# A change to a kernel

A Trainium2 kernel in raw Bass. Each change is traced through the code before it is run; then its result is given, and at the end why.

## The inputs

From the reference program:

~~~python
D_MODEL = 1024
BATCH = 1
SEQ = 256
DEPTH = 2
CHUNK = 64
N_MIXERS = 2
N_CONV_LAYERS = (DEPTH + 1) // 2
N_MLA_LAYERS = DEPTH // 2
D_FF = 2816
FFN_RES_WEIGHT = 0.5
CONV_WIDTH = 31
N_HEADS = 8
QK_NOPE = 128
QK_ROPE = 64
V_HEAD = 128
Q_LORA = 512
KV_LORA = 256
ROPE_THETA = 10000.0
Q_BLOCK = 128
RMS_EPS = 1e-6
POS_OFFSET_MAX = 65536
DEPTH_2 = 1
GRID_W = 64
CTX_LEN = 256
HG_HEADS = 4
HG_DK = 128
HG_DV = 128
HG_KEY = HG_HEADS * HG_DK
HG_VAL = HG_HEADS * HG_DV
HG_CHUNK = 64
ATT_HEADS = 8
ATT_KV_HEADS = 2
ATT_HEAD_DIM = 64
ATT_GROUPS = ATT_HEADS // ATT_KV_HEADS
ATT_Q = ATT_HEADS * ATT_HEAD_DIM
ATT_KV = ATT_KV_HEADS * ATT_HEAD_DIM
ROPE_AXIS_DIM = ATT_HEAD_DIM // 2
N_EXPERTS = 16
EC_CAPACITY_FACTOR = 2
EXPERT_FF = 1024
IN_SPLITS = (HG_KEY, HG_KEY, HG_KEY, HG_VAL, HG_VAL, ATT_Q, ATT_KV, ATT_KV, D_MODEL, D_MODEL)
IN_COLS = 3 * HG_KEY + 2 * HG_VAL + ATT_Q + 2 * ATT_KV + 2 * D_MODEL
N_MOD = 6
NORM_EPS = 1e-6
_drawn_inputs = setup_inputs
def setup_inputs(seed=0):
    out = dict(first_inputs(seed))
    for name, value in second_inputs(seed + 1).items():
        if name != "x":
            out[name + "_2"] = value
    return out
def setup_inputs(seed=0):
    import zlib
    import numpy as np
    out = dict(_drawn_inputs(seed))
    spreads = {}
    factors = {'ffn_norm1': 4.048,
     'mix_norm': 3.57,
     'ffn_norm2': 4.658,
     'conv_norm': 3.602,
     'mla_q_norm': 8.0,
     'mla_kv_norm': 8.0,
     'ctx_2': 4.542,
     'b_mod_2': 3.941,
     'norm2_g_2': 3.02,
     'hg_norm_g_2': 4.694,
     'q_norm_g_2': 8.0,
     'k_norm_g_2': 8.0}
    for name, (base, spread) in spreads.items():
        noise = np.random.default_rng([zlib.crc32(name.encode()), seed]).standard_normal(out[name].shape)
        drawn = base * np.exp(spread * noise) if base else spread * noise
        out[name] = __import__('jax').numpy.asarray(drawn.astype(out[name].dtype))
    for name, factor in factors.items():
        out[name] = (out[name] * factor).astype(out[name].dtype)
    return out
~~~

## The kernel

This version passes the check below. Parts that the changes do not touch are left out, as marked.

~~~python
from contextlib import ExitStack
import numpy as np
import concourse.bass as bass
from concourse import mybir
F32 = mybir.dt.float32
F32R = mybir.dt.float32r
I32 = mybir.dt.int32
U8 = mybir.dt.uint8
BF16 = mybir.dt.bfloat16
ALU = mybir.AluOpType
ACT = mybir.ActivationFunctionType
AX_X = mybir.AxisListType.X
P = 128
D = 1024
KD = D // P
T = 256
TT = T // P
FF = 2816
EPS = 1e-6
SLOTS = 6
# ... lines 21 to 33 left out
EXPERTS, CAP, EFF = 16, 32, 1024
# ... lines 35 to 37 left out
STREAM = [("ffn0", 33), ("pw1", 8), ("mod", 24), ("pw2", 4), ("ffn1", 33), ("ffn2", 33), ("mla_a", 4), ("uq", 4),
          ("ukv", 2), ("mla_o", 4), ("ffn3", 33), ("w_in", 21), ("branch", 4), ("w_out", 4), ("experts", 12 * EXPERTS)]
FIRST = {}
_at = 0
for _name, _n in STREAM:
    FIRST[_name] = _at
# ... lines 44 to 64 left out
def constant_table():
    p = np.arange(P)
    parts = {
        "ident": np.eye(P),
# ... lines 69 to 90 left out
    parts["iota"] = np.tile(np.arange(1, CAP + 1), (P, 1))
# ... lines 92 to 112 left out
def build(nc, x, positions, ffn_norm1, ffn1_w1, ffn1_w3, ffn1_w2, mix_norm, ffn_norm2, ffn2_w1, ffn2_w3, ffn2_w2,
# ... lines 114 to 125 left out
    with ExitStack() as ctx:
# ... lines 127 to 129 left out
        def sem(name):
            if name not in sems:
                sems[name] = ctx.enter_context(nc.semaphore(name))
            return sems[name]
        ps = ctx.enter_context(nc.psum_tensor("banks", [P, 8, 512], F32))
        def banks(first, n):
            return ps[:, first:first + n, :].rearrange("p b c -> p (b c)")
        ring = sb("ring", [P, SLOTS, SLOT])
        h = sb("h", [P, KD, T])
        xn = sb("xn", [P, KD, 2 * T])
# ... lines 140 to 150 left out
        tok = sb("tok", [P, TT, D])
# ... lines 152 to 154 left out
        router = sb("router", [P, KD, EXPERTS])
# ... lines 156 to 166 left out
        def split_tensor(name, shape, first):
            return nc.alloc_sbuf_tensor_at(name, shape, F32R, offset=arena_at + 4 * first)
# ... lines 169 to 174 left out
        ident, ones = const("ident"), const("ones")
        class Region:
            def __init__(self):
                self.at = 0
            def take(self, *shape, rows=P):
                n = int(np.prod(shape))
                view = arena[0:rows, self.at:self.at + n]
                self.at += n
                assert self.at <= ARENA, self.at
                names = [f"d{i}" for i in range(len(shape))]
                if len(shape) > 1:
                    sizes = dict(zip(names, shape))
                    view = view.rearrange(f"p ({' '.join(names)}) -> p {' '.join(names)}", **sizes)
                return view
        r0 = Region()
        rows_a, rows_b, rows_dw = r0.take(P, rows=N_ROWS_A), r0.take(P, rows=N_ROWS_B), r0.take(D, rows=CONV_W)
        mask_in = r0.take(len(LEVELS) + 1, P).bitcast(I32)
        r1 = Region()
        PAD = CONV_W - 1
        conv_in, conv_acc, glu_sig = r1.take(KD, PAD + T), r1.take(KD, T), r1.take(2, 2 * T)
        cond_pad, mod_rows = r1.take(KD, 32), r1.take(2, 512)
        assert max(r0.at, r1.at) <= LOW
        r2 = Region()
        latent, latent_n = r2.take(6, T), r2.take(6, T)
        q_nope, k_nope = r2.take(MLA_HEADS, T), r2.take(MLA_HEADS, T)
        rope_in, rope_a, rope_b = r2.take(5, T), r2.take(5, T), r2.take(5, T)
        v_tok, o_mla = r2.take(TT, MLA_HEADS, VH), r2.take(MLA_HEADS, T)
        mla_p, mla_pt = r2.take(2, 384), r2.take(2, 3, P)
        cos_t, sin_t, ang, turns, pos_f = (r2.take(T) for _ in range(5))
        r3 = Region()
        hg_q = r3.take(HG_HEADS, T)
        key_f, key_b = r3.take(HG_HEADS, 2 * T), r3.take(HG_HEADS, 2 * T)
        log_f, log_b = r3.take(HG_HEADS, 2 * T), r3.take(HG_HEADS, 2 * T)
        hg_v = r3.take(4, 512)
        att_q, att_k = r3.take(4, T), r3.take(ATT_KV, 2 * T)
        att_v = r3.take(4, P)
        gate_a, gate_b = r3.take(KD, T), r3.take(KD, T)
        pre_x, pre_c = r3.take(2, HG_HEADS, T + 1), r3.take(2, HG_HEADS, T + 1)
        hg_gate = silu_gate[:, :, :].rearrange("p a (b t) -> p (a b) t", t=T)
        state0 = hidden[:, :, :, :].rearrange("p a b t -> p (a b t)").rearrange("p (d h v) -> p d h v", d=2, h=HG_HEADS)
        decay = squares[:, :, :].rearrange("p k t -> p (k t)").rearrange("p (r d h t) -> p r d h t", r=2, d=2, h=HG_HEADS)
        q_lvl = log_f.rearrange("p a t -> p (a t)").rearrange("p (r h t) -> p r h t", r=2, h=HG_HEADS)
        k_lvl = log_b.rearrange("p a t -> p (a t)").rearrange("p (r h t) -> p r h t", r=2, h=HG_HEADS)
        hg_p = tok[:, :, :].rearrange("p s (h t) -> p s h t", h=HG_HEADS)
        key_dec = xn[:, 0:4, :].rearrange("p k t -> p (k t)").rearrange("p (d h t) -> p d h t", d=2, h=HG_HEADS)
        key_dec_t = xn[:, 4:8, :].rearrange("p k t -> p (k t)").rearrange("p (d s c) -> p d s c", d=2, s=TT)
        q_dec = decay[:, 0]
        o_sq = decay[:, 1, 0]
        o_hg = decay[:, 1, 1]
        att_rot = q_lvl.rearrange("p r h t -> p (r h t)")
        att_sq = k_lvl.rearrange("p r h t -> p (r h t)")
        att_qr = key_f.rearrange("p a t -> p (a t)")[:, 0:4 * T].rearrange("p (a t) -> p a t", t=T)
        att_kr = key_f.rearrange("p a t -> p (a t)")[:, 4 * T:8 * T].rearrange("p (a t) -> p a t", t=2 * T)
        att_p = key_b.rearrange("p a t -> p (a t)")[:, 0:1024].rearrange("p (r k) -> p r k", r=2)
        att_pt = key_b.rearrange("p a t -> p (a t)")[:, 1024:2048].rearrange("p (r k q) -> p r k q", r=2, k=4)
        att_rinv = pre_c.rearrange("p d h t -> p (d h t)")[:, 0:2048]
# ... lines 231 to 238 stand in the diff
        aff, aff_e = r4.take(TT, EXPERTS), r4.take(TT, EXPERTS)
        aff_t, work_a, work_b, chosen, slot_t = (r4.take(T) for _ in range(5))
        slot_tok = r4.take(TT, EXPERTS)
        top8 = r4.take(8)
        AHEAD = SLOTS
        ahead = r4.take(AHEAD, SLOT)
        assert r4.at <= ARENA
        slot_full = [sem(f"slot_full_{i}") for i in range(SLOTS)]
        slot_free = sem("slot_free")
        half_done = sem("half_done")
        def wait_free(sp, n, more=0):
            if n >= SLOTS:
                sp.wait_ge(slot_free, n - SLOTS + 1 + more)
        def wait_full(pe, n, more=0):
            pe.wait_ge(slot_full[n % SLOTS], 16 * (n // SLOTS + 1) + more)
        def wait_done(eng, n, more=0):
            if n in HALF:
                eng.wait_ge(half_done, HALF[n] + 2 + more)
            else:
                eng.wait_ge(slot_free, n + 1 + more)
        def slot(n):
            return ring[:, n % SLOTS, :]
        def half_slot(n, o, columns):
            if columns:
                return slot(n).rearrange("p (k c) -> p k c", k=KD)[:, :, o * P:o * P + P]
            return slot(n)[:, o * D:o * D + D].rearrange("p (k c) -> p k c", k=KD)
# ... lines 265 to 275 left out
        def _(sp):
            def load(n, src, view, more=0):
                wait_free(sp, n, more)
                sp.dma_start(view, src).then_inc(slot_full[n % SLOTS], 16)
            def cols(n, w, first, width, k_tiles):
                load(n, w.rearrange("(k p) c -> p k c", p=P)[:, :, first:first + width],
                     slot(n)[:, 0:k_tiles * width].rearrange("p (k c) -> p k c", k=k_tiles))
            sp.dma_start(consts[:, :], constants).then_inc(sem("consts_in"), 16)
            sp.dma_start(tok[:, :, :], x[0].rearrange("(t p) d -> p t d", p=P)).then_inc(sem("x_in"), 16)
            def ffn(f):
                n0 = FIRST[f"ffn{f}"]
                w1, w3, w2 = w_ffn[f]
                def up(n, w, c, more):
                    wait_free(sp, n, more)
                    src = w.rearrange("(k p) (s c) -> s p k c", p=P, c=FF_CHUNK)[bass.ds(c, 1)]
                    sp.dma_start(slot(n).rearrange("p (k c) -> p k c", k=KD),
                                 src.rearrange("o p k c -> p (o k) c")).then_inc(slot_full[n % SLOTS], 16)
                def down(n, c, more):
                    wait_free(sp, n, more)
                    src = w2.rearrange("(s k p) c -> s p k c", p=P, k=2)[bass.ds(c, 1)]
                    sp.dma_start(slot(n).rearrange("p (k c) -> p k c", k=2),
# ... lines 297 to 299 left out
                first = 2 if f == 0 else 0
                for c in range(first):
# ... lines 302 to 305 left out
                with sp.Fori(0, (FF_STEPS - 1 - first) // 2) as i:
                    for j in range(first, first + 2):
# ... lines 308 to 315 left out
            for c in range(12):
                for half in range(2):
                    n = FIRST["mod"] + 2 * c + half
                    load(n, w_mod_2[0].rearrange("(k p) c -> p k c", p=P)[:, 4 * half:4 * half + 4, 512 * c:512 * c + 512],
                         slot(n).rearrange("p (k c) -> p k c", k=4))
# ... lines 321 to 343 left out
            def expert_slot(s, e, more=None):
                n = FIRST["experts"] + 12 * e + s
                view = slot(n).rearrange("p (k c) -> p k c", k=2)
                src = exp_tiles[s][e] if more is None else exp_tiles[s][e:][bass.ds(more, 1)].rearrange("o p k c -> p (o k) c")
                sp.dma_start(view, src).then_inc(slot_full[n % SLOTS], 16)
            for s in range(SLOTS):
                wait_free(sp, FIRST["experts"] + s)
                expert_slot(s, 0)
            sp.wait_ge(sem("merged_ready"), 1)
            for i in range(AHEAD):
                sp.dma_start(ahead[:, i, :].rearrange("p (k c) -> p k c", k=2), exp_tiles[SLOTS + i][0]
                             ).then_inc(sem(f"ahead_{i}"), 16)
            for s in range(SLOTS):
                sp.wait_ge(slot_free, FIRST["experts"] + s + 1)
                expert_slot(s, 1)
            with sp.Fori(0, EXPERTS - 2) as i:
                for s in range(12):
                    e, s = (1, s + 6) if s < 6 else (2, s - 6)
                    wait_free(sp, FIRST["experts"] + 12 * e + s, 12 * i)
                    expert_slot(s, e, i)
            for s in range(SLOTS, 12):
                wait_free(sp, FIRST["experts"] + 12 * (EXPERTS - 1) + s)
                expert_slot(s, EXPERTS - 1)
            for t in range(TT):
                sp.wait_ge(sem("rows_out"), 2 * t + 2)
                sp.dma_start(out[0].rearrange("(t p) d -> t p d", p=P)[t], tok[:, t, :]).then_inc(sem("stored"), 16)
            sp.wait_ge(sem("stored"), 16 * TT)
        @block.tensor
        def _(pe):
# ... lines 373 to 389 left out
            for k in range(KD):
                for t in range(TT):
                    last = pe.transpose(ps[:, 2 + k // 2, (k % 2) * T + t * P:(k % 2) * T + t * P + P],
                                        tok[:, t, k * P:k * P + P], ident)
            last.then_inc(sem("x_turned"), 1)
            pe.wait_ge(sem("rows_in"), 16 * (len(ROWS_A) + len(ROWS_B) + 1))
            pe.transpose(ps[:, 0, 0:N_ROWS_A], rows_a, ident[0:N_ROWS_A, 0:N_ROWS_A])
            pe.transpose(ps[:, 1, 0:N_ROWS_B], rows_b, ident[0:N_ROWS_B, 0:N_ROWS_B])
            for k in range(KD):
                last = pe.transpose(ps[:, 6, k * CONV_W:(k + 1) * CONV_W], rows_dw[:, k * P:k * P + P],
                                    ident[0:CONV_W, 0:CONV_W])
            last.then_inc(sem("rows_turned"), 1)
            def sum_squares(m, k_tiles, n, bank, first=0):
                pe.wait_ge(sem("squares_ready"), m)
                for k in range(k_tiles):
                    last = mm(ps[:, bank, 0:n], ones[:, 0:P], squares[:, first + k, 0:n],
                              start=(k == 0), stop=(k == k_tiles - 1))
                last.then_inc(sem("sumsq_ready"), 1)
            x_in = xn[:, :, T:2 * T]
            def ffn(f, norm):
                n0 = FIRST[f"ffn{f}"]
                steps = FF_STEPS * f
                def up(n, bank, more, first=False):
                    for o in range(2):
                        wait_split(n, o, more)
                        for k in range(KD):
                            if first and o == 0 and k % 2 == 0:
                                wait_x(f"ffn{f}", k // 2 + 1)
                            last = mm3(ps[:, bank, o * T:o * T + T], n, o, k, lambda part: x_split[:, part, k, :],
                                       start=(k == 0), stop=(k == KD - 1))
                        last.then_inc(half_done, 1)
                def down(n, c, more_slot, more):
                    pe.wait_ge(sem("hid_split_ready"), steps + c + 1 + more)
# ... lines 423 to 429 left out
                up(n0, 4, 0, first=True)
# ... lines 431 to 437 left out
                with pe.Fori(0, FF_STEPS // 2) as i:
# ... lines 439 to 445 left out
            def split_product(n, bank):
                for o in range(2):
                    wait_split(n, o)
                    for k in range(KD):
                        last = mm3(ps[:, bank, o * T:o * T + T], n, o, k, lambda part: x_split[:, part, k, :],
                                   start=(k == 0), stop=(k == KD - 1))
                    last.then_inc(half_done, 1)
            def square_product(name, n_slots, src, bank0=0, k_tiles=KD, half_cols=256):
                for j in range(n_slots):
# ... lines 455 to 457 left out
                    for o in range(per):
                        tile = j * per + o
                        for k in range(k_tiles):
                            last = mm(ps[:, bank0 + tile // 2, (tile % 2) * T:(tile % 2) * T + T],
                                      slot(n)[:, k * half_cols + o * P:k * half_cols + o * P + P], src[:, k, :],
# ... lines 463 to 480 left out
            for c in range(12):
                if c >= 2:
                    pe.wait_ge(sem("mod_copied"), c - 1)
                for half in range(2):
                    n = FIRST["mod"] + 2 * c + half
                    wait_full(pe, n)
                    for j in range(4):
                        last = mm(ps[32 * j:32 * j + 32, 5 + c % 2, :], cond_pad[:, 4 * half + j, :],
                                  slot(n)[:, 512 * j:512 * j + 512], start=(half == 0), stop=(half == 1))
# ... lines 490 to 502 left out
            for j in range(4):
                n = FIRST["mla_a"] + j
                wait_full(pe, n)
                for o in range(2):
                    for k in range(KD):
                        if j < 3:
                            last = mm(ps[:, j, o * T:o * T + T], slot(n)[:, k * 256 + o * P:k * 256 + o * P + P],
                                      x_in[:, k, :], start=(k == 0), stop=(k == KD - 1))
                        else:
                            last = mm(ps[64 * o:64 * o + 64, j, 0:T], slot(n)[:, k * ROPE:k * ROPE + ROPE],
# ... lines 513 to 517 left out
            for j in range(4):
# ... lines 519 to 523 left out
                for o in range(2):
                    for k in range(4):
                        mm(ps[:, b, o * T:o * T + T], slot(n)[:, k * 384 + 192 * o:k * 384 + 192 * o + P],
                           latent_n[:, k, :], start=(k == 0), stop=(k == 3))
                for k in range(4):
                    for o in range(2):
                        c = k * 384 + 192 * o + NOPE
                        last = mm(ps[64 * o:64 * o + 64, b + 1, 0:T], slot(n)[:, c:c + ROPE], latent_n[:, k, :],
# ... lines 532 to 534 left out
            for j in range(2):
# ... lines 536 to 539 left out
                for o in range(4):
                    for k in range(2):
                        mm(ps[:, o // 2, (o % 2) * T:(o % 2) * T + T], slot(n)[:, k * D + 256 * o:k * D + 256 * o + P],
                           latent_n[:, 4 + k, :], start=(k == 0), stop=(k == 1))
                for t in range(TT):
                    for k in range(2):
                        w = slot(n)[:, k * D:(k + 1) * D].rearrange("p (o c) -> p o c", o=4)[:, :, NOPE:NOPE + VH]
# ... lines 547 to 567 left out
            def mla_turn(hd):
# ... lines 569 to 571 left out
                for b in range(3):
                    last = pe.transpose(ps[:, 2 + hd % 2, b * P:b * P + P], mla_p[:, hd % 2, b * P:b * P + P], ident)
# ... lines 574 to 594 left out
            for k in range(KD):
                for t in range(TT):
                    last = pe.transpose(ps[:, k // 2, (k % 2) * T + t * P:(k % 2) * T + t * P + P],
                                        tok[:, t, k * P:k * P + P], ident)
# ... lines 599 to 614 left out
            for step, (name, s) in enumerate(PROJ):
# ... lines 616 to 620 left out
                if name in ("ff", "fb"):
                    for o in range(2):
                        for k in range(KD):
                            last = mm(ps[:, b + o, :], slot(n)[:, k * 256 + o * P:k * 256 + o * P + P], xn[:, k, :],
                                      start=(k == 0), stop=(k == KD - 1))
                elif name == "i":
                    for t in range(4):
                        for k in range(KD):
                            last = mm(ps[:, b + t // 2, (t % 2) * T:(t % 2) * T + T], xn[:, k, t * P:t * P + P],
                                      slot(n)[:, k * 256:k * 256 + 256], start=(k == 0), stop=(k == KD - 1))
                elif name == "ak":
                    for o in range(ATT_KV):
                        for k in range(KD):
                            for half in range(2):
                                c = k * 256 + o * ATT_HD
                                last = mm(ps[64 * half:64 * half + 64, b + o, :], slot(n)[:, c:c + ATT_HD], xn[:, k, :],
                                          start=(k == 0), stop=(k == KD - 1))
                elif name == "av":
                    for t in range(4):
                        for k in range(KD):
                            last = mm(ps[:, b, t * P:t * P + P], xn[:, k, t * P:t * P + P],
                                      slot(n)[:, k * 256 + P:k * 256 + 256], start=(k == 0), stop=(k == KD - 1))
                else:
                    for o in range(2):
                        for k in range(KD):
                            last = mm(ps[:, b, o * T:o * T + T], slot(n)[:, k * 256 + o * P:k * 256 + o * P + P],
# ... lines 647 to 655 left out
            for dr in range(2):
                for s in range(TT):
                    for hd in range(HG_HEADS):
                        last = pe.transpose(ps[:, 2 * dr + s, hd * P:hd * P + P], key_dec[:, dr, hd, s * P:s * P + P], ident)
# ... lines 660 to 706 left out
            def att_turn(u):
# ... lines 708 to 710 left out
                for b in range(4):
                    last = pe.transpose(ps[:, 2 + u % 2, b * P:b * P + P], att_p[:, u % 2, b * P:b * P + P], ident)
# ... lines 713 to 732 left out
            for br, src in ((0, o_hg), (1, o_att)):
                if br == 1:
                    pe.wait_ge(sem("o_att_ready"), 1)
                for j in range(2):
# ... lines 737 to 740 left out
                    for o in range(4):
                        for k in range(4):
                            last = mm(ps[:, 2 * j + o // 2, (o % 2) * T:(o % 2) * T + T],
                                      slot(n)[:, k * 512 + o * P:k * 512 + o * P + P], src[:, k, :],
# ... lines 745 to 748 left out
            sum_squares(13, KD, T, 0)
            pe.wait_ge(sem("modulated"), 3)
            pe.wait_ge(sem("router_in"), 16)
            for t in range(TT):
                for k in range(KD):
                    last = mm(ps[:, 1, t * EXPERTS:(t + 1) * EXPERTS], x_in[:, k, t * P:t * P + P], router[:, k, :],
                              start=(k == 0), stop=(k == KD - 1))
            last.then_inc(sem("router_scores"), 1)
            for k in range(KD):
                for t in range(TT):
                    last = pe.transpose(ps[:, 4 + 2 * t + k // 4, (k % 4) * P:(k % 4) * P + P],
                                        x_in[:, k, t * P:t * P + P], ident)
            last.then_inc(sem("rows_back"), 1)
            pe.wait_ge(sem("aff_ready"), 1)
            for t in range(TT):
                last = pe.transpose(ps[0:EXPERTS, 0, t * P:t * P + P], aff[:, t, :], ident)
            last.then_inc(sem("aff_turned"), 1)
            pe.wait_ge(sem("slots_chosen"), 1)
            for t in range(TT):
                last = pe.transpose(ps[:, 1, t * EXPERTS:(t + 1) * EXPERTS], slot_t[0:EXPERTS, t * P:t * P + P],
                                    ident[0:EXPERTS, 0:EXPERTS])
            last.then_inc(sem("slots_turned"), 1)
            pe.wait_ge(sem("pick_ready"), 1)
# ... lines 772 to 789 stand in the diff
                        for half in range(2):
                            g = 32 * (2 * k + half)
                            last = mm(ps[g:g + 32, 4 + m, :], src[:, 2 * j + k, :],
                                      w[:, k * D + 512 * half:k * D + 512 * half + 512],
# ... lines 794 to 799 stand in the diff
                pe.wait_ge(sem("hid_ready"), more + (e + 1))
                pe.wait_ge(sem("spread_cur_ready"), more + (e + 1))
                for c in range(4):
                    last = mm(ps[:, 7, 64 * c:64 * c + 64], hid_e[0:64, P * c:P * c + P], ident[0:64, 0:64],
                              start=True, stop=True)
# ... lines 805 to 812 stand in the diff
                    half = d // 4
                    last = mm(ps[:, d // 2, (d % 2) * T:(d % 2) * T + T],
                              y_e[32 * half:32 * half + 32, (d % 4) * P:(d % 4) * P + P],
                              spread_cur[32 * half:32 * half + 32, :], start=False, stop=False, skip_group_check=True)
                last.then_inc(sem("spread_free"), 1)
            def take_first(s):
                if s < SLOTS:
                    wait_full(pe, FIRST["experts"] + s)
# ... lines 821 to 834 stand in the diff
                for k in range(KD):
                    last = pe.transpose(ps[:, 2 * t + k // 4, (k % 4) * P:(k % 4) * P + P], x_in[:, k, t * P:t * P + P], ident)
                    if k % 4 == 3:
                        last.then_inc(sem("out_turned"), 1)
        @block.scalar
        def _(act):
            fn = act.activation
            for rows, table, inputs in ((rows_a, ROWS_A, vectors_a), (rows_b, ROWS_B, vectors_b)):
                for name, first in table.items():
                    src = as_rows(inputs[name])
                    act.dma_start(rows[first:first + src.shape[0], :], src).then_inc(sem("rows_in"), 16)
            act.dma_start(rows_dw, conv_w_dw[0]).then_inc(sem("rows_in"), 16)
            for j, g in enumerate((q_norm_g_2, k_norm_g_2)):
                for half in range(2):
                    act.dma_start(qk_gain[64 * half:64 * half + 64, j:j + 1], g.rearrange("a d -> d a")
                                  ).then_inc(sem("gains_in"), 16)
            act.dma_start(mask_in, masks).then_inc(sem("masks_in"), 16)
            act.dma_start(router[:, :, :], w_router_2[0].rearrange("(k p) e -> p k e", p=P)).then_inc(sem("router_in"), 16)
            act.dma_start(pos_i[:, :], positions.partition_broadcast(P)).then_inc(sem("positions_in"), 16)
            act.wait_ge(sem("x_turned"), 1)
            fn(h[:, :, :].rearrange("p k t -> p (k t)"), banks(2, 4), ACT.Copy).then_inc(sem("h_loaded"), 1)
            act.dma_start(tok[:, :, :], ctx_2[0].rearrange("(t p) d -> p t d", p=P)).then_inc(sem("ctx_in"), 16)
            act.wait_ge(sem("vectors_ready"), 1)
            fn(cond_pad[:, :, 0:2], vec_b[:, 0:2 * KD].rearrange("p (c k) -> p k c", c=2), ACT.Silu
# ... lines 859 to 861 left out
            def square(src, first, n):
                k_tiles = src.shape[1]
                fn(squares[:, first:first + k_tiles, 0:n], src, ACT.Square).then_inc(sem("squares_ready"), 1)
            def root(m, bank, dim, region=0, n=T):
                act.wait_ge(sem("sumsq_ready"), m)
                fn(std[:, region:region + n], ps[:, bank, 0:n], ACT.Ln, bias=eps_col[:, 0:1],
# ... lines 868 to 871 left out
            x_in = xn[:, :, T:2 * T]
            def split_hi(n, o, columns=True, more_halves=0, more_full=0):
# ... lines 874 to 880 left out
                fn(half_part(n, o, 0), half_slot(n, o, columns), ACT.Copy).then_inc(sem("half_hi"), 1)
# ... lines 882 to 884 left out
            def x_hi(norm):
                for g in range(2):
# ... lines 887 to 890 left out
                    fn(x_split[:, 0, 4 * g:4 * g + 4, :], x_in[:, 4 * g:4 * g + 4, :], ACT.Copy).then_inc(sem("x_hi"), 1)
            def ffn(f, norm, gain):
# ... lines 893 to 895 left out
                for k in range(KD):
                    if k % 2 == 0 and f > 0:
                        act.wait_ge(sem("h_updated"), 4 * (UPDATES[f] - 1) + k // 2 + 1)
                    ins = fn(x_split[:, 0, k, :], h[:, k, :], ACT.Copy, scale=gain[:, k:k + 1])
# ... lines 900 to 905 left out
                def gate(c, more):
                    act.wait_ge(sem("gate_scaled"), steps + c + 1 + more)
                    fn(silu_gate[:, c % 2, :], silu_gate[:, c % 2, :], ACT.Silu).then_inc(sem("silu_ready"), 1)
                def hidden_hi(c, more):
                    act.wait_ge(sem("hidden_ready"), steps + c + 1 + more)
                    fn(hid_split[:, c % 2, 0, :, :], hidden[:, c % 2, :, :], ACT.Copy).then_inc(sem("hid_hi"), 1)
                gate(0, 0)
                with act.Fori(0, FF_STEPS // 2) as i:
# ... lines 914 to 941 left out
            for c in range(12):
# ... lines 943 to 945 left out
                fn(mod_rows[:, c % 2, :], ps[:, 5 + c % 2, :], ACT.Copy).then_inc(sem("mod_copied"), 1)
# ... lines 947 to 951 left out
            for g in range(2):
# ... lines 953 to 957 left out
                fn(x_split[:, 0, 4 * g:4 * g + 4, :], x_g, ACT.Silu)
                fn(x_g, x_g, ACT.Silu).then_inc(sem("x_hi"), 1)
# ... lines 960 to 974 left out
            fn(rope_in[:, 4, :], ps[:, 3, 0:T], ACT.Copy)
            root(7, 4, Q_LORA)
            root(8, 7, KV_LORA, region=T)
            for j in range(4):
                b = 5 if j % 2 == 0 else 0
                wait_done(act, FIRST["uq"] + j)
                fn(q_nope[:, 2 * j:2 * j + 2, :].rearrange("p a t -> p (a t)"), ps[:, b, :], ACT.Copy)
                fn(rope_in[:, j, :], ps[:, b + 1, 0:T], ACT.Copy).then_inc(sem("uq_taken"), 1)
            for j in range(2):
                wait_done(act, FIRST["ukv"] + j)
                fn(k_nope[:, 4 * j:4 * j + 4, :].rearrange("p a t -> p (a t)"), banks(0, 2), ACT.Copy)
                fn(v_tok[:, :, 4 * j:4 * j + 4, :].rearrange("p s a v -> p s (a v)"), ps[:, 2:4, :], ACT.Copy
# ... lines 987 to 995 left out
            def mla_copy(hd):
# ... lines 997 to 999 left out
                fn(mla_pt[:, hd % 2, :, :].rearrange("p b q -> p (b q)"), ps[:, 2 + hd % 2, 0:3 * P], ACT.Copy
# ... lines 1001 to 1016 left out
            for m, c, half in ((11, 1, 0), (12, 0, 1)):
                act.wait_ge(sem("xn_ready"), XN[m])
                for k in range(KD):
                    o = xn[:, k, half * T:half * T + T]
# ... lines 1021 to 1026 left out
            for step, (name, s) in enumerate(PROJ):
# ... lines 1028 to 1034 left out
                if name == "q":
                    last = fn(hg_q[:, 2 * s:2 * s + 2, :].rearrange("p a t -> p (a t)"), one, ACT.Copy)
# ... lines 1037 to 1040 left out
                elif name == "i":
                    last = fn(hg_v[:, :, 256 * i:256 * i + 256].rearrange("p (b t) c -> p b t c", b=2),
                              two.rearrange("p b (t c) -> p b t c", c=256), ACT.Copy)
                elif name == "g":
                    last = fn(hg_gate[:, 2 * i:2 * i + 2, :].rearrange("p a t -> p (a t)"), one, ACT.Silu)
                elif name == "aq":
                    last = fn(att_q[:, 2 * i:2 * i + 2, :].rearrange("p a t -> p (a t)"), one, ACT.Copy)
                elif name == "ak":
                    last = fn(att_k, two, ACT.Copy)
                elif name == "av":
                    last = fn(att_v.rearrange("p b c -> p (b c)"), one, ACT.Copy)
# ... lines 1052 to 1070 left out
            fn(key_dec_t.rearrange("p d s c -> p (d s c)"), banks(0, 4), ACT.Copy).then_inc(sem("key_dec_t_ready"), 1)
            act.wait_ge(sem("state_product"), 1)
            fn(state0.rearrange("p d h v -> p (d h v)"), banks(4, 2), ACT.Copy).then_inc(sem("state_ready"), 1)
# ... lines 1074 to 1093 left out
                fn(att_p[:, u % 2, :], ps[:, u % 2, :], ACT.Exp, bias=att_stat[:, 0, u:u + 1], scale=ATT_SCALE,
                   accum_out=att_stat[:, 1, u:u + 1]).then_inc(sem("att_exp"), 1)
            def att_copy(u):
                act.wait_ge(sem("att_p_turned"), u + 1)
                if u >= 2:
                    act.wait_ge(sem("att_out"), u - 1)
                fn(att_pt[:, u % 2, :, :].rearrange("p k q -> p (k q)"), ps[:, 2 + u % 2, :], ACT.Copy
                   ).then_inc(sem("att_pt"), 1)
            for i in range(n_units + 1):
                if i < n_units:
                    att_exp(i)
                if i >= 1:
                    att_copy(i - 1)
            act.wait_ge(sem("att_out"), n_units)
            fn(o_att.rearrange("p a t -> p (a t)"), banks(4, 2), ACT.Copy).then_inc(sem("o_att_ready"), 1)
            act.wait_ge(sem("h_updated"), 4 * 7)
            square(h[:, :, :], 0, T)
            root(13, 0, D)
            act.wait_ge(sem("xn_ready"), XN[13])
            for k in range(KD):
                last = fn(x_in[:, k, :], x_in[:, k, :], ACT.Identity, bias=mod[:, 3 * KD + k, 0:1])
            last.then_inc(sem("modulated"), 1)
            act.wait_ge(sem("logits_ready"), 1)
# ... lines 1117 to 1151 stand in the diff
            for t in range(TT):
                for c in range(2):
                    act.wait_ge(sem("out_turned"), 2 * t + c + 1)
                    fn(tok[:, t, 512 * c:512 * c + 512], ps[:, 2 * t + c, :], ACT.Copy).then_inc(sem("rows_out"), 1)
        @block.vector
        def _(dve):
            steps = [0]
            def step(ins):
                ins.then_inc(sem("dve_step"), 1)
                steps[0] += 1
            def settle():
                dve.wait_ge(sem("dve_step"), steps[0])
            x_in = xn[:, :, T:2 * T]
            dve.memset(cond_pad, 0.0).then_inc(sem("pad_cleared"), 1)
            step(dve.memset(zero_w[:, :], 0.0))
            dve.memset(eps_col[:, :], EPS).then_inc(sem("eps_set"), 1)
            dve.wait_ge(sem("rows_turned"), 1)
            step(dve.tensor_copy(vec_a[:, :], ps[:, 0, 0:N_ROWS_A]))
            step(dve.tensor_copy(vec_b[:, :], ps[:, 1, 0:N_ROWS_B]))
            dve.tensor_copy(w_dw[:, :, :].rearrange("p k w -> p (k w)"), ps[:, 6, 0:KD * CONV_W]
                            ).then_inc(sem("vectors_ready"), 1)
            dve.wait_ge(sem("masks_in"), 16)
            step(dve.tensor_copy(mask[:, :, :], mask_in))
# ... lines 1175 to 1231 left out
            def ffn(f, norm, after_slot=None, after=None):
# ... lines 1233 to 1237 left out
                def scaled(c, dst, bank):
                    return dve.tensor_tensor(dst, ps[:, bank + c % 2, :].rearrange("p (k t) -> p k t", t=T), scale, ALU.mult)
                def gate(n, c, more_halves, more):
# ... lines 1241 to 1243 left out
                def combine(n, c, more_halves, more):
                    wait_done(dve, n, more_halves)
                    scaled(c, hidden[:, c % 2, :, :], 6).then_inc(sem("up_scaled"), 1)
                    dve.wait_ge(sem("up_scaled"), done + c + 1 + more)
                    dve.wait_ge(sem("silu_ready"), done + c + 1 + more)
                    flat = hidden[:, c % 2, :, :].rearrange("p k t -> p (k t)")
                    dve.tensor_tensor(flat, silu_gate[:, c % 2, :], flat, ALU.mult).then_inc(sem("hidden_ready"), 1)
                    dve.wait_ge(sem("hid_hi"), done + c + 1 + more)
# ... lines 1252 to 1255 left out
                with dve.Fori(0, FF_STEPS // 2) as i:
# ... lines 1257 to 1287 left out
            def taps(pair, first, last):
                if first == 0:
                    dve.wait_ge(sem("glu_ready"), pair + 1)
                    settle()
                for w in range(first, last):
# ... lines 1293 to 1332 left out
            for i, (first, c, g) in enumerate(((KD, 0, "norm1_g_2"), (KD, 1, "norm1_g_2"), (4 * KD, 0, "norm2_g_2"))):
                ins = dve.scalar_tensor_tensor(gain_mod[:, i, :], mod[:, first:first + KD, c], 1.0,
# ... lines 1335 to 1409 left out
            normed(11, xn[:, :, 0:T], banks(0, 4).rearrange("p (k t) -> p k t", t=T), gain_mod[:, 1, :], region=T)
# ... lines 1411 to 1474 left out
            step(dve.memset(tok[:, :, :].rearrange("p t d -> p (t d)"), 0.0))
# ... lines 1476 to 1562 left out
            scores = ps[:, 1, 0:TT * EXPERTS].rearrange("p (t e) -> p t e", t=TT)
            step(dve.tensor_reduce(small[:, 8:10], scores, AX_X, ALU.max))
            settle()
            dve.tensor_tensor(aff_e, scores, small[:, 8:10].unsqueeze(2).to_broadcast([P, TT, EXPERTS]), ALU.subtract
                              ).then_inc(sem("logits_ready"), 1)
            dve.wait_ge(sem("aff_exp"), 1)
            step(dve.tensor_reduce(small[:, 10:12], aff_e, AX_X, ALU.add))
            settle()
            step(dve.reciprocal(small[:, 12:14], small[:, 10:12]))
            settle()
            dve.tensor_tensor(aff, aff_e, small[:, 12:14].unsqueeze(2).to_broadcast([P, TT, EXPERTS]), ALU.mult
                              ).then_inc(sem("aff_ready"), 1)
            dve.wait_ge(sem("aff_turned"), 1)
            E16 = slice(0, EXPERTS)
            step(dve.tensor_copy(aff_t[E16, :], ps[E16, 0, 0:T]))
            src, other = aff_t, (work_a, work_b)
            for i in range(CAP // 8):
                settle()
                step(dve.max(top8[E16, :], src[E16, :]))
                settle()
                dst = other[i % 2]
                step(dve.match_replace(dst[E16, :], top8[E16, :], src[E16, :], -1.0))
                src = dst
            settle()
            step(dve.tensor_scalar(chosen[E16, :], src[E16, :], 0.0, None, ALU.is_lt))
            settle()
            step(dve.tensor_tensor_scan(slot_t[E16, :], ones[E16, :], chosen[E16, :], 0.0, ALU.mult, ALU.add))
            settle()
# ... lines 1591 to 1597 stand in the diff
                step(dve.tensor_tensor(picks[:, t, 0:EXPERTS, :], iota,
                                       slot_tok[:, t, :].unsqueeze(2).to_broadcast([P, EXPERTS, CAP]), ALU.is_equal))
            settle()
            for t in range(TT):
                last = dve.tensor_tensor(picks[:, TT + t, 0:EXPERTS, :], picks[:, t, 0:EXPERTS, :],
                                         aff[:, t, :].unsqueeze(2).to_broadcast([P, EXPERTS, CAP]), ALU.mult)
            last.then_inc(sem("pick_ready"), 1)
            with dve.Fori(0, EXPERTS) as e:
                dve.wait_ge(sem("half_g_ready"), e + 1)
                dve.tensor_tensor(gate_sum[0:64, :], ps[0:64, 4, :], half_g[0:64, :], ALU.add
                                  ).then_inc(sem("gate_sum_ready"), 1)
                dve.wait_ge(sem("half_u_ready"), e + 1)
                dve.tensor_tensor(up_sum[0:64, :], ps[0:64, 5, :], half_u[0:64, :], ALU.add).then_inc(sem("up_sum_ready"), 1)
                dve.wait_ge(sem("up_sum_ready"), e + 1)
                dve.wait_ge(sem("gate_act_ready"), e + 1)
                dve.tensor_tensor(hid_e[0:64, :], gate_act[0:64, :], up_sum[0:64, :], ALU.mult).then_inc(sem("hid_ready"), 1)
                dve.wait_ge(sem("half_y_ready"), e + 1)
                dve.tensor_tensor(y_e[0:64, :], ps[0:64, 6, :], half_y[0:64, :], ALU.add).then_inc(sem("y_ready"), 1)
            dve.wait_ge(sem("spread_free"), EXPERTS)
            for k in range(KD):
                last = dve.scalar_tensor_tensor(h[:, k, :], ps[:, k // 2, (k % 2) * T:(k % 2) * T + T],
                                                mod[:, 5 * KD + k, 0:1], h[:, k, :], ALU.mult, ALU.add)
                if k % 2 == 1:
# ... lines 1621 to 1642 left out
~~~

## The check

Each version is built for the chip and then run in the instruction-level simulator with its race detector on. The run must end, and the outputs must be finite and agree with the reference within bounds. A version can fail by a data race, a semaphore race, a deadlock, NaN or inf, wrong values, a read of memory that it has not written, or a refusal by the build. The simulator fills memory that was never written with NaN and refuses most reads of bytes that still belong to an earlier tile. The race detector takes semaphore waits and drains, with what follows from them, as order. Queue order serves between TensorE's matmuls and transposes, except in the row-tile case below; on another engine it does not order a compute instruction's write after an earlier compute instruction's read, whatever the distance. It also counts as data races, when nothing orders them, two engines on one PSUM bank and 32-partition quadrant, reads included; two matmuls from different row tiles of one tiling mode into one bank and quadrant; and two Pool instructions in which different Q7 cores both read or both write the same 16 partitions, the cores being counted from each operand's start partition. A wait on an engine's compute instruction covers its earlier compute instructions. Most reads of SBUF or PSUM bytes last written under another tensor's name are refused, padding included.

## Change 1, to the kernel above

~~~diff
--- before.py
+++ after.py
@@ -231,8 +231,10 @@
         o_att = hg_q
         merged = xn[:, :, 0:T]
         r4 = Region()
-        picks = r4.take(2 * TT, EXPERTS + 1, CAP)
-        pick_cur, x_cur, spread_cur = r4.take(2 * TT, CAP), r4.take(KD, CAP), r4.take(T)
+        x_exp = xn
+        FIRST_EXPERTS = 4
+        picks = r4.take(2 * TT, EXPERTS, CAP)
+        pick_cur, x_cur, spread_cur = r4.take(TT, CAP), r4.take(KD, CAP), r4.take(T)
         half_g, half_u, half_y, gate_act = r4.take(512), r4.take(512), r4.take(512), r4.take(512)
         gate_sum, up_sum, hid_e, y_e = r4.take(512), r4.take(512), r4.take(512), r4.take(512)
         hid_t = r4.take(KD, CAP)
@@ -772,18 +774,19 @@
             pe.wait_ge(sem("rows_copied"), 1)
             for b in range(4):
                 mm(banks(b, 1), zero_w[:, 0:P], zero_w[:, :], start=True, stop=False, skip_group_check=True)
-            def gather(more, e):
+            def gather(k, bank, column, first, n):
+                o = ps[:, bank, column:column + n * CAP]
+                for t in range(TT):
+                    last = mm(o, tok[:, t, k * P:k * P + P], picks[:, t, first:first + n, :], start=(t == 0),
+                              stop=(t == TT - 1))
+                return last
+            def spread(more, e):
                 pe.wait_ge(sem("pick_cur_ready"), more + (e + 1))
-                for k in range(KD):
-                    for t in range(TT):
-                        last = mm(ps[:, 7, k * CAP:(k + 1) * CAP], tok[:, t, k * P:k * P + P], pick_cur[:, t, :],
-                                  start=(t == 0), stop=(t == TT - 1))
                 for t in range(TT):
                     for g in (0, 32):
-                        last = mm(ps[g:g + 32, 7, T + t * P:T + t * P + P], pick_cur[:, TT + t, :], ident,
-                                  start=True, stop=True)
-                last.then_inc(sem("gathered"), 1)
-            def expert(more, e, take):
+                        last = mm(ps[g:g + 32, 7, T + t * P:T + t * P + P], pick_cur[:, t, :], ident, start=True, stop=True)
+                last.then_inc(sem("spread_turned"), 1)
+            def expert(more, e, take, first=False, final=False):
                 def product(m, j, src):
                     w = take(4 * m + j)
                     for k in range(2):
@@ -794,6 +797,7 @@
                                       start=(j == 0), stop=(j == 3))
                     done(last)
                 pe.wait_ge(sem("x_cur_ready"), more + (e + 1))
+                pe.wait_ge(sem("x_exp_taken"), 2 if first else 2 + KD)
                 for m in range(2):
                     for j in range(4):
                         product(m, j, x_cur)
@@ -805,8 +809,10 @@
                 last.then_inc(sem("hid_turned"), 1)
                 pe.wait_ge(sem("hid_t_ready"), more + (e + 1))
                 for j in range(4):
-                    if j == 2:
-                        gather(more, e + 1)
+                    if j == 2 and not final:
+                        spread(more, e + 1)
+                        if first:
+                            gather_others()
                     product(2, j, hid_t)
                 pe.wait_ge(sem("y_ready"), more + (e + 1))
                 for d in range(KD):
@@ -821,14 +827,24 @@
                     return slot(FIRST["experts"] + s)
                 pe.wait_ge(sem(f"ahead_{s - SLOTS}"), 16)
                 return ahead[:, s - SLOTS, :]
-            gather(0, 0)
-            expert(0, 0, take_first)
-            with pe.Fori(0, EXPERTS - 1) as i:
-                def take(s):
-                    n = FIRST["experts"] + 12 + s
-                    wait_full(pe, n - AHEAD, 32 * i)
-                    return slot(n)
-                expert(i, 1, take)
+            def gather_others():
+                for k in range(KD):
+                    if k >= 2:
+                        pe.wait_ge(sem("x_exp_taken"), 2 + k - 1)
+                    gather(k, 4 + k % 2, 0, FIRST_EXPERTS, EXPERTS - FIRST_EXPERTS).then_inc(sem("x_exp_product"), 1)
+            for k in range(KD):
+                last = gather(k, 4 + k // 4, (k % 4) * P, 0, FIRST_EXPERTS)
+                if k % 4 == 3:
+                    last.then_inc(sem("x_exp_product"), 1)
+            spread(0, 0)
+            expert(0, 0, take_first, first=True)
+            def take_later(s, more, e):
+                n = FIRST["experts"] + 12 * e + s
+                wait_full(pe, n - AHEAD, more * 32)
+                return slot(n)
+            with pe.Fori(0, EXPERTS - 2) as i:
+                expert(i, 1, lambda s: take_later(s, i, 1))
+            expert(0, EXPERTS - 1, lambda s: take_later(s, 0, EXPERTS - 1), final=True)
             sum_squares(14, KD, T, 4)
             pe.wait_ge(sem("xn_ready"), XN[14])
             for t in range(TT):
@@ -1117,35 +1133,53 @@
             fn(aff_e.rearrange("p t e -> p (t e)"), aff_e.rearrange("p t e -> p (t e)"), ACT.Exp).then_inc(sem("aff_exp"), 1)
             act.wait_ge(sem("rows_back"), 1)
             fn(tok[:, :, :].rearrange("p t d -> p (t d)"), banks(4, 4), ACT.Copy).then_inc(sem("rows_copied"), 1)
-            flat_picks = pick_cur.rearrange("p k c -> p (k c)")
+            def pick_of(more, e):
+                fn(pick_cur, picks[:, TT:2 * TT, e:, :][:, :, bass.ds(more, 1), :].rearrange("p k o c -> p k (o c)"),
+                   ACT.Copy).then_inc(sem("pick_cur_ready"), 1)
             def rows_of(more, e):
-                act.wait_ge(sem("gathered"), more + (e + 1))
-                fn(x_cur.rearrange("p k c -> p (k c)"), ps[:, 7, 0:KD * CAP], ACT.Copy).then_inc(sem("x_cur_ready"), 1)
+                fn(x_cur, x_exp[:, :, e * CAP:][:, :, bass.ds(more * CAP, CAP)], ACT.Copy).then_inc(sem("x_cur_ready"), 1)
             def spread_of(more, e):
+                act.wait_ge(sem("spread_turned"), more + (e + 1))
                 fn(spread_cur[0:64, :], ps[0:64, 7, T:2 * T], ACT.Copy).then_inc(sem("spread_cur_ready"), 1)
+            def expert(more, first=False, final=False):
+                n = FIRST["experts"]
+                wait_done(act, n + 3, more * 12)
+                fn(half_g[0:64, :], ps[64:128, 4, :], ACT.Copy).then_inc(sem("half_g_ready"), 1)
+                act.wait_ge(sem("gate_sum_ready"), more + 1)
+                fn(gate_act[0:64, :], gate_sum[0:64, :], ACT.Silu).then_inc(sem("gate_act_ready"), 1)
+                wait_done(act, n + 7, more * 12)
+                fn(half_u[0:64, :], ps[64:128, 5, :], ACT.Copy).then_inc(sem("half_u_ready"), 1)
+                if not final:
+                    pick_of(more, 1)
+                act.wait_ge(sem("hid_turned"), more + 1)
+                fn(hid_t.rearrange("p (h c) s -> p h c s", h=2),
+                   ps[:, 7, 0:256].rearrange("p (c h s) -> p h c s", c=4, h=2), ACT.Copy).then_inc(sem("hid_t_ready"), 1)
+                if first:
+                    for k in range(KD):
+                        act.wait_ge(sem("x_exp_product"), 2 + k + 1)
+                        fn(x_exp[:, k, FIRST_EXPERTS * CAP:], ps[:, 4 + k % 2, 0:(EXPERTS - FIRST_EXPERTS) * CAP], ACT.Copy
+                           ).then_inc(sem("x_exp_taken"), 1)
+                    act.wait_ge(sem("x_exp_taken"), 2 + KD)
+                if not final:
+                    rows_of(more, 1)
+                wait_done(act, n + 11, more * 12)
+                fn(half_y[0:64, :], ps[64:128, 6, :], ACT.Copy).then_inc(sem("half_y_ready"), 1)
+                if not final:
+                    act.wait_ge(sem("spread_free"), more + 1)
+                    spread_of(more, 1)
             act.wait_ge(sem("pick_ready"), 1)
-            fn(pick_cur, picks[:, :, 0, :], ACT.Copy).then_inc(sem("pick_cur_ready"), 1)
+            pick_of(0, 0)
+            for b in range(2):
+                act.wait_ge(sem("x_exp_product"), b + 1)
+                fn(x_exp[:, 4 * b:4 * b + 4, 0:FIRST_EXPERTS * CAP],
+                   ps[:, 4 + b, :].rearrange("p (k c) -> p k c", k=4), ACT.Copy).then_inc(sem("x_exp_taken"), 1)
+            act.wait_ge(sem("x_exp_taken"), 2)
             rows_of(0, 0)
             spread_of(0, 0)
-            with act.Fori(0, EXPERTS) as e:
-                n = FIRST["experts"]
-                wait_done(act, n + 3, 12 * e)
-                fn(half_g[0:64, :], ps[64:128, 4, :], ACT.Copy).then_inc(sem("half_g_ready"), 1)
-                act.wait_ge(sem("gate_sum_ready"), e + 1)
-                fn(gate_act[0:64, :], gate_sum[0:64, :], ACT.Silu).then_inc(sem("gate_act_ready"), 1)
-                wait_done(act, n + 7, 12 * e)
-                fn(half_u[0:64, :], ps[64:128, 5, :], ACT.Copy).then_inc(sem("half_u_ready"), 1)
-                act.wait_ge(sem("gathered"), e + 1)
-                fn(pick_cur, picks[:, :, 1:, :][:, :, bass.ds(e, 1), :].rearrange("p k o c -> p k (o c)"), ACT.Copy
-                   ).then_inc(sem("pick_cur_ready"), 1)
-                act.wait_ge(sem("hid_turned"), e + 1)
-                fn(hid_t.rearrange("p (h c) s -> p h c s", h=2),
-                   ps[:, 7, 0:256].rearrange("p (c h s) -> p h c s", c=4, h=2), ACT.Copy).then_inc(sem("hid_t_ready"), 1)
-                rows_of(e, 1)
-                wait_done(act, n + 11, 12 * e)
-                fn(half_y[0:64, :], ps[64:128, 6, :], ACT.Copy).then_inc(sem("half_y_ready"), 1)
-                act.wait_ge(sem("spread_free"), e + 1)
-                spread_of(e, 1)
+            expert(0, first=True)
+            with act.Fori(1, EXPERTS - 1) as e:
+                expert(e)
+            expert(EXPERTS - 1, final=True)
             act.wait_ge(sem("h_updated"), 4 * 8)
             square(h[:, :, :], 0, T)
             root(14, 4, D)
@@ -1591,7 +1625,6 @@
             dve.tensor_tensor(slot_t[E16, :], slot_t[E16, :], chosen[E16, :], ALU.mult).then_inc(sem("slots_chosen"), 1)
             dve.wait_ge(sem("slots_turned"), 1)
             step(dve.tensor_copy(slot_tok.rearrange("p t e -> p (t e)"), ps[:, 1, 0:TT * EXPERTS]))
-            step(dve.memset(picks[:, :, EXPERTS, :], 0.0))
             settle()
             iota = const("iota").unsqueeze(1).to_broadcast([P, EXPERTS, CAP])
             for t in range(TT):
~~~

### Trace

1. Diff, in order.
   - Region r4: `x_exp = xn`, `FIRST_EXPERTS = 4`, `picks` from 17 to 16 experts, `pick_cur` from `2 * TT` to `TT` rows. All later r4 names move down.
   - PE: `gather` now writes a whole column group for several experts. `spread` does the transposes into bank 7 with `spread_turned`. `expert` gets `first`/`final`, a wait on `x_exp_taken` and a call of `gather_others` (banks 4 and 5, `x_exp_product`). The loop becomes expert 0, `Fori(0, 14)`, expert 15.
   - ACT: `pick_of`, `rows_of` from `x_exp`, `spread_of`, `expert`, a peeled first and last trip, and evacuation of banks 4 and 5 into `xn`.
   - DVE: the memset of `picks[:, :, EXPERTS, :]` is gone.

2. Layout. In words, the old start of `ahead` is 2176+128+256+256 = 2816, plus 4096 for eight 512-word buffers, 256 for `hid_t`, 64 for `aff` and `aff_e`, 1280, 32 and 8, giving 8552. The new one is 8552 − 128 − 64 = 8360, and it ends at 20648 instead of 20840. Does the earlier start hit live bytes when SP fills it after `merged_ready`? In r3, `log_b` covers 7168 to 9216, so the extra words 8360 to 8552 lie in `log_b` (`att_sq`). Its attention use precedes `o_att` and the merge. `ahead` already overlapped `log_b` from 8552 up. No new live tensor is reached.

3. Removed memset. Who reads expert index 16? `gather` reads `picks[:, t, 0:4]` and `[4:16]`. `pick_of(more, 1)` reads index more+1; with more at most 14 that is 15, because `if not final` drops more = 15. Every byte read is written by the two DVE loops before `pick_ready`, which PE and ACT both wait on. The `settle()` kept after `step(dve.tensor_copy(slot_tok...` still orders `slot_tok`.

4. First gather. For k = 0..7, `gather(k, 4 + k // 4, (k % 4) * P, 0, 4)` writes 4·32 = 128 columns; columns reach 511, one bank each. Each k runs t = 0 with start and t = 1 without. The start of k = 1 clears the bits of bank 4, but k = 0 has already finished, so its data stays, as the Trainium skill's PSUM page states (bits are cleared, not data). Banks 0 to 3, zeroed for the running output, are not touched by any start. ACT's earlier read of banks 4 to 7 into `tok` is closed by `pe.wait_ge(sem("rows_copied"), 1)`.

5. Do ACT's writes into `xn` meet readers? Columns 0:256 of `xn` were `merged`; columns 256:512 were `x_in`. PE's last reads of `x_in` are the router products and the `rows_back` transposes, earlier than the gather matmul behind `x_exp_product`. Merged reads are earlier still. ACT's evacuation waits `x_exp_product` 1, then 2, and `rows_of(0, 0)` waits `x_exp_taken` 2, so the ACT to ACT read is ordered. Shapes are [P,4,128] on both sides.

6. Bank 7. `spread(0, 0)` writes columns 256:512 on quadrants 0 and 1, ACT waits `spread_turned` 1, then copies. PE's next bank 7 write is the `hid_turned` group, behind `spread_cur_ready` ≥ 1. In expert 0, `spread(0, 1)` comes after `hid_t_ready` ≥ 1, so ACT's bank 7 read has ended. Middle trip, PE i = 6 (expert 7): `spread_cur_ready` ≥ 8, and ACT's trip 6 made the eighth increment. `spread(6, 2)` waits `pick_cur_ready` ≥ 9; ACT trip 7 makes it through `pick_of(7, 1)`. It turns pick 8, as expected.

7. `pick_cur` overwrite. `pick_of(more, 1)` follows `wait_done(act, n + 7, more * 12)`, an increment on PE matmuls issued after the earlier `spread`; matmuls complete in program order according to the Trainium skill's TensorE page. `x_cur` is read by products m = 0 and 1 only, both covered by the same wait before `rows_of(more, 1)`.

8. `gather_others` in expert 0. Does it collide with the readers of banks 4 and 5? DVE's reads precede `hid_ready`, which PE awaited. ACT's `half_g` and `half_u` copies precede `hid_t_ready`, also awaited. For k = 2, PE waits `x_exp_taken` ≥ 3, the evacuation of k = 0 from bank 4; for k = 7 it waits ≥ 8, the evacuation of k = 5 from bank 5. ACT waits `x_exp_product` 3 to 10, matching two plus eight increments. While ACT reads bank 4, PE writes bank 5. The open group of product m = 2 is in bank 6, unaffected by starts in 4, 5 and 7.

9. After `gather_others`, expert 1 writes bank 4. `pe.wait_ge(sem("x_exp_taken"), 2 if first else 2 + KD)` demands 10, the final count, so ACT's last copies are over. ACT itself waits 10 before `rows_of(0, 1)`. Expert x sits at columns 32x: the first group fills 0:128, the second fills 128:512 with 12·32 = 384 columns. `rows_of(14, 1)` reads 32+448 = 480 to 512, in bounds.

10. Deadlock test, expert 0. PE needs `pick_cur_ready` 2; ACT issues it after `half_u`, before waiting on `hid_turned`. PE gives `hid_turned`, ACT gives `hid_t_ready`, then the handshakes of step 8 alternate. ACT then waits for slot n+11, which PE frees without another ACT signal. Next come `half_y_ready`, DVE's `y_ready`, PE's `spread_free`, ACT's `spread_of`. `spread_turned` ≥ 2 was given before product j = 2. No cycle.

11. Last trips. PE's loop ends at i = 13, expert 14, which turns pick 15. Final: `take_later(s, 0, 15)` waits on `n - AHEAD` with n = FIRST + 180 + s; compared with the old form at i = 14, 168/6 = 28 more fills give 448 = 32·14. Equal. The slot parity matches, since 12e is a multiple of 6. ACT `Fori(1, 15)` covers 1 to 14, then `expert(15, final=True)` skips pick, rows and spread. Totals of `x_cur_ready` and `spread_cur_ready` are 16; PE awaits 16 at expert 15. DVE still sees 16 of `half_g_ready`, `half_u_ready` and `half_y_ready`.

12. `spread_cur` and the tail. `spread_of(more, 1)` follows `spread_free` ≥ more+1, after PE's last read. The later DVE write of normalised rows into `xn` follows `half_y_ready` 16, whose ACT instruction comes after the last `rows_of`. `tok` is read last by `gather_others`, well before ACT rewrites it behind `out_turned`.

13. Operands. The ACT outputs are SBUF with PSUM or SBUF inputs, legal. A [P,12,32] moving operand against a [P,384] output has equal counts and is under 512; the body of `mm` is left out, so a shape check there remains the small doubt. `more * CAP` scales a loop value, as `12 * e` does in the old waits.

14. Weighing: no fault found. The riskiest new access is ACT's evacuation of banks 4 and 5 beside PE's next products and gathers, closed by the `x_exp_taken` waits at 2+k−1 and at 2+KD. The aliasing of `xn` is closed by `x_exp_product`. The forecast is a pass.

Verdict before the run: it passes the check (chance of passing: 88 in 100).

### Result

The version passed the check.

## Why change 1 passed

A near version deadlocked:

~~~text
DeadlockException: Deadlock detected!
simulate(): machine quiescent with 51 timeline(s) still parked — deadlock:
  core 0 I-5231: parked on SemWait { wait: SyncWait { sync_type: semaphore, id: 188, ant_name: Some("pick_cur_ready"), wait_mode: sem_ge_imm, wait_value: Some(17), wait_reg: None }, receive_overhead_ns: 29 }
  core 0 I-618: parked on SemWait { wait: SyncWait { sync_type: semaphore, id: 117, ant_name: Some("rows_out"), wait_mode: sem_ge_imm, wait_value: Some(2), wait_reg: None }, receive_overhead_ns: 0 }
[cut]
~~~

From that version to this one:

~~~diff
--- before.py
+++ after.py
@@ -810,5 +810,5 @@
                 pe.wait_ge(sem("hid_t_ready"), more + (e + 1))
                 for j in range(4):
-                    if j == 2:
+                    if j == 2 and not final:
                         spread(more, e + 1)
                         if first:
@@ -1160,4 +1160,5 @@
                         fn(x_exp[:, k, FIRST_EXPERTS * CAP:], ps[:, 4 + k % 2, 0:(EXPERTS - FIRST_EXPERTS) * CAP], ACT.Copy
                            ).then_inc(sem("x_exp_taken"), 1)
+                    act.wait_ge(sem("x_exp_taken"), 2 + KD)
                 if not final:
                     rows_of(more, 1)
~~~

The easiest place to break is the peeled last expert on PE. ACT signals `pick_cur_ready` once in `pick_of(0, 0)` and then under `if not final` for experts 0 to 14, which makes 16 increments. On PE, `spread(more, e + 1)` waits for `more + (e + 1)` of its own argument. In the loop's last trip, i = 13, this is `spread(13, 2)` with a wait of 16, which is met. In `expert(0, EXPERTS - 1, ..., final=True)` the same call would be `spread(0, 16)` with a wait of 17. The line `if j == 2 and not final:` skips it.

The near version had plain `if j == 2:`. Its run parked I-5231 on `pick_cur_ready` with `wait_value: Some(17)`, exactly one more than ACT ever gives. The I-618 wait on `rows_out` is likely the SP store, held up as a consequence. The rule that a count above all increments never arrives follows from the code and is shown by the message.

The gathers also hold. PE reuses bank 4 or 5 only after `x_exp_taken` reaches 2+k−1, and expert 1 waits for `2 + KD` = 10, the total of 2 + 8 increments.

On a chip. No chip run of this version is shown, and a pass in the simulator leaves that open.

The trace in hindsight. The forecast was right. Step 11 comes nearest to deciding it: it counts 16 signals of `x_cur_ready` and `spread_cur_ready`, and ends the PE loop at expert 14, which turns pick 15. It names the skip of pick, rows and spread only for ACT. The PE skip in the last expert, where a wait for 17 would stand against 16 `pick_cur_ready` increments, is never tested, and step 10 tests only expert 0 for a cycle. Steps 8 and 9 recount correctly: k = 7 waits 8, expert 1 waits 10. Step 2 rests partly on left-out attention and merge lines, and step 13 leaves the body of `mm` as a doubt. The pass settles both for the simulator.

To carry over. When a loop that prepares the next item loses its dummy extra item and has its last trip peeled, count the producer's increments on one engine against the highest wait on the other, and check that both engines skip the preparation in the last trip.
